# A change to a kernel

A Trainium2 kernel in Tile. Each change is traced through the code before it is run; then its result is given, and at the end why.

## The inputs

From the reference program:

~~~python
D_MODEL = 1024
BATCH = 1
SEQ = 256
DEPTH = 1
D_MIX = D_MODEL
ATTN_HEADS = 8
ATTN_HD = 64
ATTN_W = ATTN_HEADS * ATTN_HD
MOBA_BLOCK = 256
MOBA_TOPK = 3
Q_BLOCK = 128
REC_HEADS = 4
REC_DK = 128
REC_DV = 128
REC_W = REC_HEADS * REC_DK
REC_VW = REC_HEADS * REC_DV
REC_CHUNK = 64
PEER_HEADS = 8
PEER_NKEYS = 128
PEER_N = PEER_NKEYS * PEER_NKEYS
PEER_DKEY = 256
PEER_TOPK = 16
PEER_TOKEN_BLOCK = 128
NORM_EPS = 1e-6
IN_WIDTHS = [ATTN_W, ATTN_W, ATTN_W, REC_W, REC_W, REC_VW, REC_VW]
IN_COLS = sum(IN_WIDTHS)
IN_SPLITS = [int(c) for c in np.cumsum(IN_WIDTHS)[:-1]]
kernel_name = 'hymba_moba_hgrn2_peer_block'
_drawn_inputs = setup_inputs
def setup_inputs(seed: int = 0) -> dict:
    key = jax.random.key(seed)
    ks = jax.random.split(key, 12)
    nrm = jax.random.normal
    x = nrm(ks[0], (BATCH, SEQ, D_MODEL), jnp.float32)
    norm1_g = 1.0 + 0.05 * nrm(ks[1], (DEPTH, D_MODEL), jnp.float32)
    w_in = nrm(ks[2], (DEPTH, D_MODEL, IN_COLS), jnp.float32) * D_MODEL ** -0.5
    rec_lb_logits = 0.5 * nrm(ks[3], (DEPTH + 1, REC_W), jnp.float32)
    rec_norm_g = 1.0 + 0.05 * nrm(ks[4], (DEPTH, REC_VW), jnp.float32)
    w_out = nrm(ks[5], (DEPTH, D_MIX, D_MODEL), jnp.float32) * D_MIX ** -0.5
    norm2_g = 1.0 + 0.05 * nrm(ks[6], (DEPTH, D_MODEL), jnp.float32)
    peer_wq = nrm(ks[7], (DEPTH, D_MODEL, PEER_HEADS * PEER_DKEY), jnp.float32) * D_MODEL ** -0.5
    peer_subkeys = nrm(ks[8], (DEPTH, PEER_HEADS, 2, PEER_NKEYS, PEER_DKEY // 2), jnp.float32) * (PEER_DKEY // 2) ** -0.5
    peer_u = nrm(ks[9], (DEPTH, PEER_N, D_MODEL), jnp.float32) * D_MODEL ** -0.5
    peer_v = 0.1 * nrm(ks[10], (DEPTH, PEER_N, D_MODEL), jnp.float32)
    normf_g = 1.0 + 0.05 * nrm(ks[11], (D_MODEL,), jnp.float32)
    return {'x': x, 'norm1_g': norm1_g, 'w_in': w_in, 'rec_lb_logits': rec_lb_logits,
            'rec_norm_g': rec_norm_g, 'w_out': w_out, 'norm2_g': norm2_g, 'peer_wq': peer_wq,
            'peer_subkeys': peer_subkeys, 'peer_u': peer_u, 'peer_v': peer_v, 'normf_g': normf_g}
def setup_inputs(seed=0):
    import zlib
    import numpy as np
    out = dict(_drawn_inputs(seed))
    spreads = {}
    factors = {'rec_lb_logits': 2.678, 'rec_norm_g': 2.937, 'norm2_g': 4.997}
    for name, (base, spread) in spreads.items():
        noise = np.random.default_rng([zlib.crc32(name.encode()), seed]).standard_normal(out[name].shape)
        drawn = base * np.exp(spread * noise) if base else spread * noise
        out[name] = __import__('jax').numpy.asarray(drawn.astype(out[name].dtype))
    for name, factor in factors.items():
        out[name] = (out[name] * factor).astype(out[name].dtype)
    return out
~~~

## The kernel

This version passes the check below. Parts that the changes do not touch are left out, as marked.

~~~python
from contextlib import ExitStack
import numpy as np
import concourse.bass as bass
import concourse.tile as tile
from concourse import mybir
from concourse._compat import with_exitstack
F32 = mybir.dt.float32
F32R = mybir.dt.float32r
F16 = mybir.dt.float16
I32 = mybir.dt.int32
U32 = mybir.dt.uint32
AF = mybir.ActivationFunctionType
OP = mybir.AluOpType
AX = mybir.AxisListType
PSUM = bass.MemoryType.PSUM
T = 256
D = 1024
EPS = 1e-6
# ... lines 19 to 32 stand in the diff
    psH = ctx.enter_context(tc.tile_pool(name="psH", bufs=2, space=PSUM))
    psG = ctx.enter_context(tc.tile_pool(name="psG", bufs=2, space=PSUM))
    pre_cm = tc.tile_pool(name="pre", bufs=1)
    pre = pre_cm.__enter__()
    ctx.enter_context(tc.manual_schedule())
    def dump(name, ap):
        if name in dbg:
            nc.sync.dma_start(dbg[name], ap)
    def bank(pool, name):
        return pool.tile([128, 512], F32, name=name, tag=pool.name)
    units = ([w_in[i] for i in range(14)] + [w_out[i] for i in range(4)] + [wq[i] for i in range(8)]
             + [pu[i] for i in range(64)] + [pv[i] for i in range(64)])
# ... lines 45 to 75 stand in the diff
    nc.gpsimd.dma_start(recgt, bass.AP(tensor=recg.tensor, offset=recg.offset, ap=[[0, 128], [1, 512]]))
    ones = pre.tile([128, 128], F32)
    nc.gpsimd.memset(ones, 1.0)
    epst = perm.tile([128, 1], F32)
    nc.gpsimd.memset(epst, EPS)
    kp = pre.tile([128, 128], I32)
    nc.gpsimd.iota(kp, pattern=[[1, 128]], base=0, channel_multiplier=-1)
    negd = pre.tile([128, 384], F32)
    nc.gpsimd.iota(negd[:, 0:128], pattern=[[1, 128]], base=0, channel_multiplier=-1,
# ... lines 85 to 92 stand in the diff
    rowt = pre.tile([128, 32], I32)
    nc.gpsimd.iota(rowt, pattern=[[0, 32]], base=0, channel_multiplier=1)
    rmask = pre.tile([128, 16, 64], F32, tag="D", bufs=2)
    nc.gpsimd.memset(rmask, 1.0)
# ... lines 97 to 110 stand in the diff
        nc.scalar.activation(xTt, xTt, AF.Square)
# ... lines 112 to 126 stand in the diff
        lv = lo.rearrange("p (c n) -> p c n", c=8)
        for dc in range(8):
            nc.tensor.matmul(p, hv[:, dc], xh[:, dc], start=(dc == 0), stop=False)
            nc.tensor.matmul(p, hv[:, dc], xl[:, dc], start=False, stop=False)
        for dc in range(8):
            nc.tensor.matmul(p, lv[:, dc], xh[:, dc], start=False, stop=(dc == 7))
    def mm_row(s, j, acc, xh, xl):
        h, lo = HL.pop(s)
        hv = h.rearrange("p (c n) -> p c n", c=2)
        lv = lo.rearrange("p (c n) -> p c n", c=2)
        for w, terms in ((hv, (xh, xl)), (lv, (xh,))):
            for c in range(2):
                dc = 2 * j + c
                for tt in range(2):
                    for xx in terms:
# ... lines 142 to 170 stand in the diff
        nc.vector.tensor_scalar(m, negd, 0.0, NEG, op0=OP.is_gt, op1=OP.mult)
        nc.vector.tensor_add(negd, negd, m)
        nc.vector.tensor_single_scalar(rowt, rowt, 31, op=OP.bitwise_and)
        xo = pre.tile([128, 32], I32, name="xo")
        nc.vector.tensor_tensor(xo, rowt, colt, op=OP.bitwise_xor)
        gt = pre.tile([128, 32], I32, name="gt")
        nc.vector.tensor_tensor(gt, colt, rowt, op=OP.is_gt)
        nc.vector.tensor_tensor(eye, colt, rowt, op=OP.is_equal)
# ... lines 179 to 194 stand in the diff
    cum = pre.tile(B4, F32)
# ... lines 196 to 214 stand in the diff
        nc.scalar.activation(sg, qq[:, h], AF.Sigmoid)
        PS["sg", h] = sg
    def ev_q2(h):
        nc.vector.tensor_mul(qq[:, h], qq[:, h], PS.pop(("sg", h)))
    def scan():
        nc.vector.tensor_scalar(lf, lf, 0.0, None, op0=OP.min)
        f2 = "p a b -> p (a b)"
        nc.vector.tensor_tensor_scan(cum.rearrange(f2), rmask.rearrange(f2), lf.rearrange(f2), 0.0,
                                     op0=OP.mult, op1=OP.add)
        dump("cum", cum)
# ... lines 225 to 231 stand in the diff
        if m == 1:
            nc.vector.tensor_copy(tv[:, :, 0:1], kv[:, :, 0:1])
            nc.vector.tensor_mul(tv[:, :, 1:2], qv[:, :, 1:2], lv_view(ft, 1)[:, :, 1:2])
            return
# ... lines 236 to 244 stand in the diff
        p = bank(psG, "pl")
        PS["lv", m] = p
        pw = p[:, 0:256].rearrange("p (i h t) -> p i h t", i=2, h=4)
        for i in range(2):
            for j in range(4):
                c = slice(i * 128 + j * 32, i * 128 + j * 32 + 32)
                for h in range(4):
                    nc.tensor.matmul(pw[j * 32:j * 32 + 32, i, h], a[:, h, c], b[:, h, c], start=True, stop=True,
                                     tile_position=(0, j * 32))
    accv = acc.rearrange("p i h t -> p (i h) t")
    def small_sel(m):
        p = PS.pop(("lv", m))[:, 0:256].rearrange("p (g t) -> p g t", t=32)
        if m == 0:
            nc.vector.tensor_mul(accv, p, eye[:, None, :].to_broadcast([128, 8, 32]))
# ... lines 259 to 275 stand in the diff
        nc.vector.tensor_mul(tq, pr, qq)
        TT["k"], TT["q"], TT["e"] = tk, tq, e
    PD = {}
    def mid_mm():
        for i in range(2):
            PD[i] = bank(psA, "pD")
        t = TT[32]
# ... lines 283 to 293 left out
    def cross_scale():
# ... lines 295 to 297 left out
    def cross_mm():
# ... lines 299 to 303 left out
    def assemble():
        for i in range(2):
            pv_ = PD[i].rearrange("p (h t) -> p h t", h=4)
            for b in range(2):
                s0 = 64 * b
                nc.scalar.copy(ST[s0:s0 + 32, i, :, s0 + 32:s0 + 64], pv_[s0:s0 + 32, :, s0 + 32:s0 + 64])
            nc.scalar.copy(ST[0:64, i, :, 64:128], pv_[0:64, :, 64:128])
# ... lines 311 to 327 stand in the diff
            PS["o", tt] = p
            for h in range(4):
                c = slice(h * 128, h * 128 + 128)
                if tt == 0:
                    nc.tensor.matmul(p[:, c], ST[:, 0, h], vr[:, 0, c], start=True, stop=True)
                else:
                    nc.tensor.matmul(p[:, c], ST[:, 2, h], vr[:, 0, c], start=True, stop=False)
# ... lines 335 to 369 stand in the diff
    SB = perm.tile([128, 8, 384], F32, tag="hn")
    mx = pre.tile([128, 2, 8], F32)
    sm = pre.tile([128, 2, 8], F32)
    def ev_qa(j, ps):
        nc.vector.scalar_tensor_tensor(qa[:, j], ps[:, 0:T], 0.125, rbc, op0=OP.mult, op1=OP.mult)
    def ev_ka(j, ps):
        nc.vector.tensor_mul(ka[:, j], ps[:, 0:T], rbc)
    def att_s(tt, h0, n):
# ... lines 378 to 385 left out
    def att_bias(tt, h0, n):
# ... lines 387 to 393 left out
    def att_max(tt):
# ... lines 395 to 397 left out
    def att_exp(tt, h):
        c = slice(0, 128) if tt == 0 else slice(128, 384)
        nc.scalar.activation(SB[:, h, c], SB[:, h, c], AF.Exp, bias=mx[:, tt, h:h + 1],
                             accum_out=sm[:, tt, h:h + 1])
    PTs = []
    def att_tr(g):
        p = bank(psG, "pt2")
        pw = p.rearrange("p (c t) -> p c t", c=4)
# ... lines 406 to 413 left out
        if g % 2 == 0:
            PTs.append(pre.tile([128, 2, 4, 128], F32, name="PT", tag="tq", bufs=3))
# ... lines 416 to 418 left out
    def att_pv():
        for tt in range(2):
            p = bank(psG, "pv")
            PS["pv", tt] = p
            for h in range(8):
                c = slice(h * 64, h * 64 + 64)
                if tt == 0:
                    nc.tensor.matmul(p[:, c], pt_of(h), va[:, 0, c], start=True, stop=True)
                else:
# ... lines 428 to 485 stand in the diff
    st = {"last": 0, "acc": 0.0, "T": 0}
    def run_bg(s, budget):
        st["acc"] = min(st["acc"] + budget, 2 * budget)
        while bg and st["acc"] > 0 and s >= st["last"] + bg[0][1]:
            cost, _, f, a = bg.pop(0)
            f(*a)
            st["acc"] -= cost
            st["last"] = s
    def open_big():
        pre_cm.__exit__(None, None, None)
        bigp = ctx.enter_context(tc.tile_pool(name="bigp", bufs=1))
        big = bigp.tile([128, 128 - NA, T], F32, name="bigB")
        flat = big.rearrange("p c t -> p (c t)")
        PS["mid"] = tc.tile_pool(name="mid", bufs=1)
        mid = PS["mid"].__enter__()
        def cut(a, n, dt=F32):
            v = flat[:, (a - NA) * T:(a - NA + n) * T]
            return v if dt == F32 else v.bitcast(dt)
        PS["bigB"] = big
        PS["hg"] = cut(16, 8).rearrange("p (c t) -> p c t", c=8)
        PS["hgH"] = mid.tile([128, 8, T], F32R, name="hgH")
        PS["hgL"] = mid.tile([128, 8, T], F32R, name="hgL")
        PS["EQ"] = cut(64, 16, F16).rearrange("p (r n) -> p r n", r=2)
        PS["JC"] = cut(80, 4, F16).rearrange("p (g k j) -> p g k j", g=8, k=16)
        PS["jk"] = cut(48, 4)
        PS["rbc"] = cut(52, 1)
        PS["sk"] = cut(40, 8).rearrange("p (c n) -> p c n", c=16)
        PS["qp"] = cut(24, 16).rearrange("p (c t) -> p c t", c=16)
        PS["V"] = cut(84, 2).rearrange("p (i h c k) -> p i h c k", i=2, h=8, c=2)
        PS["IX"] = cut(86, 2, U32).rearrange("p (i h c k) -> p i h c k", i=2, h=8, c=2)
        PS["IXF"] = cut(88, 1, F16).rearrange("p (i h c k) -> p i h c k", i=2, h=8, c=2)
        PS["C"] = cut(90, 4).rearrange("p (i h k) -> p i h k", i=2, h=8)
        PS["SV"] = cut(94, 1).rearrange("p (i h k) -> p i h k", i=2, h=8)
        PS["PX"] = cut(95, 1, U32).rearrange("p (i h k) -> p i h k", i=2, h=8)
        PS["dec"] = cut(96, 8, F16).rearrange("p (r n) -> p r n", r=16)
        PS["I12"] = cut(104, 2).rearrange("p (r n) -> p r n", r=2)
        PS["S2"] = cut(106, 2).rearrange("p (r n) -> p r n", r=4)
        PS["SC"] = cut(112, 16).rearrange("p (i h c n) -> p i h c n", i=2, h=8, c=2)
    def open_a():
        PS["mid"].__exit__(None, None, None)
        ap = ctx.enter_context(tc.tile_pool(name="bigpa", bufs=1))
        PS["bigA"] = ap.tile([128, NA, T], F32, name="bigA")
    def chunk(c):
        return PS["bigA"][:, c] if c < NA else PS["bigB"][:, c - NA]
    def chunks(a, b):
        if a < min(b, NA):
            yield a, min(b, NA), PS["bigA"][:, a:min(b, NA)]
        if max(a, NA) < b:
# ... lines 534 to 553 stand in the diff
                       allow_small_or_imprecise_dtypes=True)
    HN = {}
    def norm2_b():
        for tt in range(2):
            nc.scalar.activation(PS["jk"], hT[:, tt], AF.Square, accum_out=ss2[:, tt:tt + 1])
        nc.scalar.activation(ss2, ss2, AF.Sqrt, bias=epst, scale=1.0 / D)
# ... lines 560 to 562 left out
        for tt in range(2):
# ... lines 564 to 567 left out
    def norm2_d(a):
        hg = PS["hg"]
        nc.vector.tensor_mul(hg[:, a:a + 4], hg[:, a:a + 4], PS["rbc"][:, None, :].to_broadcast([128, 4, T]))
# ... lines 571 to 574 left out
    def ev_qp(j, p):
# ... lines 576 to 582 left out
    def scores(h):
        p = bank(psG, "psc")
        pw = p.rearrange("p (i c n) -> p i c n", i=2, c=2)
        for tt in range(2):
# ... lines 587 to 598 left out
    RT = {}
    def routing():
# ... lines 601 to 651 left out
        def gates():
            sv = SV.rearrange("p i h k -> p (i h) k")
            nc.vector.tensor_sub(ge, sv, sv[:, :, 0:1].to_broadcast([128, 16, 16]))
            nc.scalar.activation(ge, ge, AF.Exp)
        def gates2():
            nc.vector.tensor_reduce(gs, ge, axis=AX.X, op=OP.add)
            nc.vector.reciprocal(gs, gs)
# ... lines 659 to 672 stand in the diff
                for r in range(2):
# ... lines 674 to 684 stand in the diff
                bg.append((0.7, 0, topk, (SV[:, tt, h], PX[:, tt, h], C[:, tt, h], PS["S2"][:, h % 4, 0:64])))
        bg.append((4.5, 0, decode, ()))
        bg.append((0.4, 0, gates, ()))
        for which in range(2):
            for tt in range(2):
                bg.append((2.2, 0, look1, (which, tt)))
                bg.append((2.2, 0, look2, (which, tt)))
                bg.append((1.5, 0, look3, (which, tt)))
# ... lines 693 to 716 stand in the diff
            C = st["C"]
            for a, b, v in chunks(0, C):
                nc.vector.tensor_mul(v[:, :, t0:t0 + 4], pw[:, a:b], v[:, :, t0:t0 + 4])
# ... lines 720 to 725 stand in the diff
        if t < T:
            nc.scalar.activation(big[:, t:T], p[:, t:T], AF.Gelu)
        if t > 0:
            tmp = wp.tile([128, T], F32, name="tmp", tag="wh")
            nc.scalar.activation(tmp[:, 0:t], p[:, 0:t], AF.Gelu)
            nc.vector.tensor_mul(big[:, 0:t], tmp[:, 0:t], big[:, 0:t])
        st["C"] = c + 1
    WS = {}
    def wsplit(c):
# ... lines 735 to 738 left out
        nc.scalar.copy(wh, chunk(c))
        nc.vector.tensor_sub(wl, chunk(c), wh.bitcast(F32))
        WS[c] = (wh, wl)
    def tail():
        pool = perm.tile([128, 3, D], F32, name="fin", tag="hn")
# ... lines 744 to 777 stand in the diff
            n = ORD[g]
            if n in ("f", "q", "qa", "ka"):
                p = bank(psH, "pp")
                mm_col(s, p[:, 0:T], XH, XL)
# ... lines 782 to 788 stand in the diff
                mm_row(s, j, PS[n], XH, XL)
        elif s < S_WQ:
# ... lines 791 to 818 stand in the diff
            wsplit(0)
            tail()
        if s >= S_V:
            wsplit(s - S_V + 1)
        pe(s)
        for f, a in hooks.pop(s, []):
            f(*a)
        if S_WQ + 2 < s < S_U:
            run_bg(s, 1.1)
# ... lines 828 to 836 stand in the diff
    X = np.asarray(x)[0]
    W = np.asarray(w_in)[0]
    qa, ka, va, qr, fr, ir, gr = [W[:, i * 512:(i + 1) * 512] for i in range(7)]
    def col(w):
        n = w.shape[1] // 256
# ... lines 842 to 849 stand in the diff
        "xT": c(X.T.reshape(8, 128, 256).transpose(1, 0, 2)),
        "x": c(X.reshape(2, 128, 1024).transpose(1, 0, 2)),
        "lbl": c(np.asarray(rec_lb_logits).reshape(2, 4, 128).transpose(2, 0, 1)),
        "recg": c(np.asarray(rec_norm_g).reshape(512)),
        "g1": c(np.asarray(norm1_g).reshape(8, 128).T),
        "g2": c(np.asarray(norm2_g).reshape(8, 128).T),
# ... lines 856 to 860 left out
def kernel(**inputs):
# ... lines 862 to 865 left out
    for name, a in layouts(**inputs).items():
        arrays["in_" + name] = a
        args.append(nc.dram_tensor("in_" + name, a.shape, mybir.dt.from_np(a.dtype), kind="ExternalInput").ap())
    args.append(nc.dram_tensor("out_0", (128, 2, D), F32, kind="ExternalOutput").ap())
# ... lines 870 to 874 left out
~~~

## The check

Each version is built for the chip and then run in the instruction-level simulator with its race detector on. The run must end, and the outputs must be finite and agree with the reference within bounds. A version can fail by a data race, a semaphore race, a deadlock, NaN or inf, wrong values, a read of memory that it has not written, or a refusal by the build. The simulator fills memory that was never written with NaN and refuses most reads of bytes that still belong to an earlier tile. Tile gives a tile its slot at its first write; tiles of one tag take their slots in the order in which the code first writes them, while other ready work may be reordered; a deadlock over slots is found when the kernel is built. The race detector takes semaphore waits and drains, with what follows from them, as order. Queue order serves between TensorE's matmuls and transposes, except in the row-tile case below; on another engine it does not order a compute instruction's write after an earlier compute instruction's read, whatever the distance. It also counts as data races, when nothing orders them, two engines on one PSUM bank and 32-partition quadrant, reads included; two matmuls from different row tiles of one tiling mode into one bank and quadrant; and two Pool instructions in which different Q7 cores both read or both write the same 16 partitions, the cores being counted from each operand's start partition. A wait on an engine's compute instruction covers its earlier compute instructions. Most reads of SBUF or PSUM bytes last written under another tensor's name are refused, padding included.

## Change 1, to the kernel above

~~~diff
--- before.py
+++ after.py
@@ -19,14 +19,15 @@
 NEG = -1e30
 GS = 1024.0
 NA = 16
+TAILN = 3
 @with_exitstack
 def block_kernel(ctx: ExitStack, tc: tile.TileContext, xT, x, lbl, recg, g1, g2, gf, skT,
                  w_in, w_out, wq, pu, pv, out, dbg=None, last_step=None):
     nc = tc.nc
     dbg = dbg or {}
     perm = ctx.enter_context(tc.tile_pool(name="perm", bufs=1))
-    rawp = ctx.enter_context(tc.tile_pool(name="rawp", bufs=3))
-    splp = ctx.enter_context(tc.tile_pool(name="splp", bufs=3))
+    rawp = ctx.enter_context(tc.tile_pool(name="rawp", bufs=4))
+    splp = ctx.enter_context(tc.tile_pool(name="splp", bufs=4))
     wp = ctx.enter_context(tc.tile_pool(name="wp", bufs=2))
     dram = ctx.enter_context(tc.tile_pool(name="dram", bufs=1, space=bass.MemoryType.DRAM))
     psA = ctx.enter_context(tc.tile_pool(name="psA", bufs=4, space=PSUM))
@@ -45,31 +46,31 @@
     S_OUT, S_WQ, S_U, S_V = 28, 36, 52, 180
     NS = 2 * len(units)
     raws, HL = {}, {}
-    def load(i):
-        if i < len(units):
-            r = rawp.tile([128, 2048], F32, name="raw")
-            raws[i] = r
-            nc.sync.dma_start(r, units[i])
+    def load(s):
+        if s < NS:
+            r = rawp.tile([128, 1024], F32, name="raw")
+            raws[s] = r
+            nc.sync.dma_start(r, units[s // 2][:, (s % 2) * 1024:(s % 2 + 1) * 1024])
     def split(s):
         if s >= NS:
             return
-        r = raws[s // 2][:, (s % 2) * 1024:(s % 2 + 1) * 1024]
+        r = raws.pop(s)
         h = splp.tile([128, 1024], F32R, name="sh")
         lo = splp.tile([128, 1024], F32R, name="sl")
         nc.scalar.copy(h, r)
         nc.vector.tensor_sub(lo, r, h.bitcast(F32))
         HL[s] = (h, lo)
-        if s % 2 == 1:
-            load(s // 2 + 3)
+        load(s + 4)
+    lbt = perm.tile([128, 2, 4], F32)
+    nc.scalar.dma_start(lbt, lbl)
+    g1t = perm.tile([128, 8], F32)
+    nc.scalar.dma_start(g1t, g1)
     xTt = pre.tile([128, 8, T], F32, tag="xt")
-    nc.sync.dma_start(xTt[:, 0:4], xT[:, 0:4])
-    nc.sync.dma_start(xTt[:, 4:8], xT[:, 4:8])
-    g1t = perm.tile([128, 8], F32)
-    nc.gpsimd.dma_start(g1t, g1)
-    for i in range(3):
+    nc.sync.dma_start(xTt[:, 0:2], xT[:, 0:2])
+    nc.sync.dma_start(xTt[:, 2:5], xT[:, 2:5])
+    nc.sync.dma_start(xTt[:, 5:8], xT[:, 5:8])
+    for i in range(4):
         load(i)
-    lbt = perm.tile([128, 2, 4], F32)
-    nc.gpsimd.dma_start(lbt, lbl)
     g2t = perm.tile([128, 8], F32)
     nc.gpsimd.dma_start(g2t, g2)
     recgt = pre.tile([128, 512], F32)
@@ -85,8 +86,8 @@
                    allow_small_or_imprecise_dtypes=True)
     nc.gpsimd.iota(negd[:, 128:384], pattern=[[1, 256]], base=-128, channel_multiplier=-1,
                    allow_small_or_imprecise_dtypes=True)
-    iota16 = perm.tile([128, 128], F16)
-    nc.gpsimd.iota(iota16, pattern=[[1, 128]], base=0, channel_multiplier=0,
+    iotaR = perm.tile([128, 128, 4], F16)
+    nc.gpsimd.iota(iotaR, pattern=[[1, 128], [0, 4]], base=0, channel_multiplier=0,
                    allow_small_or_imprecise_dtypes=True)
     colt = pre.tile([128, 32], I32)
     nc.gpsimd.iota(colt, pattern=[[1, 32]], base=0, channel_multiplier=0)
@@ -97,14 +98,26 @@
     nc.gpsimd.memset(rmask[:, :, 0:1], 0.0)
     ST = pre.tile([128, 3, 4, 128], F32)
     nc.gpsimd.memset(ST, 0.0)
-    xg = pre.tile([128, 8, T], F32, tag="b0")
+    lb = perm.tile([128, 4], F32)
+    oml = perm.tile([128, 4], F32)
+    lbm = perm.tile([128, 4], F32)
+    lbe = perm.tile([128, 2, 4], F32)
+    nc.vector.tensor_max(lbm, lbt[:, 0], lbt[:, 1])
+    nc.vector.tensor_sub(lbe, lbt, lbm[:, None, :].to_broadcast([128, 2, 4]))
+    nc.scalar.activation(lbe, lbe, AF.Exp)
     XH = pre.tile([128, 8, T], F32R)
     XL = pre.tile([128, 8, T], F32R)
-    for a in range(0, 8, 4):
-        for dc in range(a, a + 4):
-            nc.vector.tensor_scalar(xg[:, dc], xTt[:, dc], g1t[:, dc:dc + 1], None, op0=OP.mult)
-        nc.scalar.copy(XH[:, a:a + 4], xg[:, a:a + 4])
-        nc.vector.tensor_sub(XL[:, a:a + 4], xg[:, a:a + 4], XH[:, a:a + 4].bitcast(F32))
+    for dc in range(8):
+        g = g1t[:, dc:dc + 1]
+        nc.scalar.activation(XH[:, dc], xTt[:, dc], AF.Copy, scale=g)
+        nc.vector.scalar_tensor_tensor(XL[:, dc], xTt[:, dc], g, XH[:, dc].bitcast(F32), op0=OP.mult, op1=OP.subtract)
+        if dc == 1:
+            split(0)
+    def lower_bound():
+        nc.vector.tensor_add(lbm, lbe[:, 0], lbe[:, 1])
+        nc.vector.reciprocal(lbm, lbm)
+        nc.vector.tensor_mul(lb, lbe[:, 0], lbm)
+        nc.vector.tensor_scalar(oml, lb, -1.0, 1.0, op0=OP.mult, op1=OP.add)
     rbc = pre.tile([128, T], F32)
     rst = perm.tile([128, 2], F32)
     def norm1():
@@ -112,15 +125,14 @@
         p = bank(psG, "pn")
         for dc in range(8):
             nc.tensor.matmul(p[:, 0:T], ones, xTt[:, dc], start=(dc == 0), stop=(dc == 7))
-        p2 = bank(psG, "pn2")
-        for tt in range(2):
-            for dc in range(8):
-                nc.tensor.matmul(p2[:, tt:tt + 1], xTt[:, dc, tt * 128:(tt + 1) * 128], ones[:, 0:1],
-                                 start=(dc == 0), stop=(dc == 7))
         nc.scalar.activation(rbc, p[:, 0:T], AF.Sqrt, bias=epst, scale=1.0 / D)
-        nc.scalar.activation(rst, p2[:, 0:2], AF.Sqrt, bias=epst, scale=1.0 / D)
         nc.vector.reciprocal(rbc, rbc)
-        nc.vector.reciprocal(rst, rst)
+    def norm1_t():
+        p = bank(psG, "pn2")
+        for tt in range(2):
+            nc.tensor.transpose(p[:, tt * 128:(tt + 1) * 128], rbc[:, tt * 128:(tt + 1) * 128], ident)
+        for tt in range(2):
+            nc.scalar.copy(rst[:, tt:tt + 1], p[:, tt * 128:tt * 128 + 1])
     def mm_col(s, p, xh, xl):
         h, lo = HL.pop(s)
         hv = h.rearrange("p (c n) -> p c n", c=8)
@@ -142,29 +154,32 @@
                         nc.tensor.matmul(acc[tt], xx[:, dc, tt * 128:(tt + 1) * 128], w[:, c],
                                          start=(dc == 0 and w is hv and xx is xh),
                                          stop=(dc == 7 and w is lv))
-    def mm_acc(s, lh, ll, acc, first, last):
-        h, lo = HL.pop(s)
-        for tt in range(2):
-            a = lh[:, tt * 128:(tt + 1) * 128]
-            b = ll[:, tt * 128:(tt + 1) * 128]
-            for dh in range(2):
-                c = slice(dh * 512, dh * 512 + 512)
-                nc.tensor.matmul(acc[2 * tt + dh], a, h[:, c], start=first, stop=False)
-            for dh in range(2):
-                c = slice(dh * 512, dh * 512 + 512)
-                nc.tensor.matmul(acc[2 * tt + dh], b, h[:, c], start=False, stop=False)
-            for dh in range(2):
-                c = slice(dh * 512, dh * 512 + 512)
-                nc.tensor.matmul(acc[2 * tt + dh], a, lo[:, c], start=False, stop=last)
-    hooks = {}
+    def mm_acc(items, acc, after=None):
+        hl = [HL.pop(it[0]) for it in items]
+        for tt in range(2):
+            for (s, lh, ll, first, last), (h, lo) in zip(items, hl):
+                a = lh[:, tt * 128:(tt + 1) * 128]
+                b = ll[:, tt * 128:(tt + 1) * 128]
+                for dh in range(2):
+                    c = slice(dh * 512, dh * 512 + 512)
+                    nc.tensor.matmul(acc[2 * tt + dh], a, h[:, c], start=first, stop=False)
+                for dh in range(2):
+                    c = slice(dh * 512, dh * 512 + 512)
+                    nc.tensor.matmul(acc[2 * tt + dh], b, h[:, c], start=False, stop=False)
+                for dh in range(2):
+                    c = slice(dh * 512, dh * 512 + 512)
+                    nc.tensor.matmul(acc[2 * tt + dh], a, lo[:, c], start=False, stop=last)
+            if after:
+                after(tt)
+    early, hooks = {}, {}
+    def ev(s, f, *a):
+        early.setdefault(s, []).append((f, a))
     def at(s, f, *a):
         hooks.setdefault(s, []).append((f, a))
     PS = {}
     ident = perm.tile([128, 128], F32)
     eye = pre.tile([128, 32], F32)
     lvl = pre.tile([128, 5, 32], I32)
-    lb = perm.tile([128, 4], F32)
-    oml = perm.tile([128, 4], F32)
     def consts():
         nc.vector.tensor_scalar(ident, kp, 0.0, None, op0=OP.is_equal)
         m = pre.tile([128, 384], F32, name="cm", tag="D", bufs=2)
@@ -179,16 +194,6 @@
         nc.vector.tensor_tensor(xo, xo, gt, op=OP.mult)
         for i in range(5):
             nc.vector.tensor_scalar(lvl[:, i], xo, float(2 ** i), None, op0=OP.is_ge)
-    def lower_bound():
-        m = perm.tile([128, 4], F32, name="lbm")
-        e = perm.tile([128, 2, 4], F32, name="lbe")
-        nc.vector.tensor_max(m, lbt[:, 0], lbt[:, 1])
-        nc.vector.tensor_sub(e, lbt, m[:, None, :].to_broadcast([128, 2, 4]))
-        nc.scalar.activation(e, e, AF.Exp)
-        nc.vector.tensor_add(m, e[:, 0], e[:, 1])
-        nc.vector.reciprocal(m, m)
-        nc.vector.tensor_mul(lb, e[:, 0], m)
-        nc.vector.tensor_scalar(oml, lb, -1.0, 1.0, op0=OP.mult, op1=OP.add)
     B4 = [128, 4, T]
     ft = pre.tile(B4, F32)
     lf = pre.tile(B4, F32)
@@ -196,19 +201,18 @@
     kk = pre.tile(B4, F32)
     qq = pre.tile(B4, F32)
     vr = pre.tile([128, 2, 512], F32)
-    gg = pre.tile([128, 2, 512], F32)
     mix = pre.tile([128, 2, D], F32)
-    MH = pre.tile([128, 8, T], F32R, tag="b0")
+    MH = pre.tile([128, 8, T], F32R)
     ML = pre.tile([128, 8, T], F32R, tag="xt")
     acc = pre.tile([128, 2, 4, 32], F32)
     def ev_f(h):
         nc.vector.tensor_mul(ft[:, h], PS.pop(h)[:, 0:T], rbc)
         nc.scalar.activation(ft[:, h], ft[:, h], AF.Sigmoid)
-    def gate_f():
-        for h in range(4):
-            nc.scalar.activation(ft[:, h], ft[:, h], AF.Identity, bias=lb[:, h:h + 1], scale=oml[:, h:h + 1])
+    def gate_f(h):
+        nc.vector.tensor_scalar(ft[:, h], ft[:, h], oml[:, h:h + 1], lb[:, h:h + 1], op0=OP.mult, op1=OP.add)
+    def gate_l():
         nc.scalar.activation(lf, ft, AF.Ln)
-        nc.scalar.activation(kk, ft, AF.Identity, bias=ones[:, 0:1], scale=-1.0)
+        nc.vector.tensor_scalar(kk, ft, -1.0, 1.0, op0=OP.mult, op1=OP.add)
     def ev_q(h):
         nc.vector.tensor_mul(qq[:, h], PS.pop(4 + h)[:, 0:T], rbc)
         sg = pre.tile([128, T], F32, name="sg", bufs=2)
@@ -225,7 +229,7 @@
     TT = {}
     def lv_view(ap, m):
         return ap.rearrange("p h (n w) -> p (h n) w", w=2 * m)
-    def lv_build(m):
+    def lv_build0(m):
         t = pre.tile(B4, F32, name="tq", bufs=3)
         TT[m] = t
         tv, kv, qv = lv_view(t, m), lv_view(kk, m), lv_view(qq, m)
@@ -236,9 +240,13 @@
         d = pre.tile(B4, F32, name="dd", tag="D", bufs=2)
         dv, cv = lv_view(d, m), lv_view(cum, m)
         nb = 4 * T // (2 * m)
-        nc.vector.tensor_sub(dv, cv, cv[:, :, m - 1:m].to_broadcast([128, nb, 2 * m]))
+        nc.gpsimd.tensor_sub(dv, cv, cv[:, :, m - 1:m].to_broadcast([128, nb, 2 * m]))
         nc.scalar.activation(dv[:, :, 0:m], dv[:, :, 0:m], AF.Exp, scale=-1.0)
         nc.scalar.activation(dv[:, :, m:2 * m], dv[:, :, m:2 * m], AF.Exp)
+        TT[m, "d"] = d
+    def lv_build(m):
+        t, d = TT[m], TT[m, "d"]
+        dv, tv, kv, qv = lv_view(d, m), lv_view(t, m), lv_view(kk, m), lv_view(qq, m)
         nc.vector.tensor_mul(tv[:, :, 0:m], dv[:, :, 0:m], kv[:, :, 0:m])
         nc.vector.tensor_mul(tv[:, :, m:2 * m], dv[:, :, m:2 * m], qv[:, :, m:2 * m])
     def small_mm(m, a, b):
@@ -259,17 +267,20 @@
         else:
             i = {1: 0, 2: 1, 4: 2, 8: 3, 16: 4}[m]
             nc.vector.copy_predicated(accv, lvl[:, i][:, None, :].to_broadcast([128, 8, 32]), p)
-    def big_build():
+    def big_build0():
         ce = cum.rearrange("p h (n w) -> p (h n) w", w=64)
         d = pre.tile(B4, F32, name="dd", tag="D", bufs=2)
         dv = d.rearrange("p h (n w) -> p (h n) w", w=64)
-        nc.vector.tensor_sub(dv, cum.rearrange("p h (n w) -> p (h n) w", w=64),
+        nc.gpsimd.tensor_sub(dv, cum.rearrange("p h (n w) -> p (h n) w", w=64),
                              ce[:, :, 63:64].to_broadcast([128, 16, 64]))
         nc.scalar.activation(d, d, AF.Exp, scale=-1.0)
         e = pre.tile([128, 16], F32, name="etot")
         nc.scalar.activation(e, ce[:, :, 63], AF.Exp)
         pr = pre.tile(B4, F32, name="dd2", tag="D", bufs=2)
         nc.scalar.activation(pr, cum, AF.Exp)
+        TT["big"] = d, pr, e
+    def big_build():
+        d, pr, e = TT["big"]
         tk = pre.tile(B4, F32, name="tk", tag="tq", bufs=3)
         tq = pre.tile(B4, F32, name="tqq", tag="tq", bufs=3)
         nc.vector.tensor_mul(tk, d, kk)
@@ -311,17 +322,18 @@
             for j in range(4):
                 nc.gpsimd.tensor_copy(ST[j * 32:j * 32 + 32, i, :, j * 32:j * 32 + 32],
                                       acc[j * 32:j * 32 + 32, i])
+    def assemble2():
         nc.scalar.copy(ST[:, 2], PD[2].rearrange("p (h t) -> p h t", h=4))
         dump("ST", ST)
     def ev_row(dst, accs):
         for tt in range(2):
             nc.scalar.activation(dst[:, tt], accs[tt], AF.Identity, scale=rst[:, tt:tt + 1])
-    def ev_g():
-        for tt in range(2):
-            sg = pre.tile([128, 512], F32, name="sgg", bufs=2)
-            nc.scalar.activation(sg, PS["g"][tt], AF.Sigmoid, scale=rst[:, tt:tt + 1])
-            nc.vector.scalar_tensor_tensor(gg[:, tt], PS["g"][tt], rst[:, tt:tt + 1], sg, op0=OP.mult, op1=OP.mult)
-            nc.vector.tensor_mul(gg[:, tt], gg[:, tt], recgt)
+    def ev_g(tt):
+        sg = pre.tile([128, 512], F32, name="sgg", bufs=2)
+        nc.scalar.activation(sg, PS["g"][tt], AF.Sigmoid, scale=rst[:, tt:tt + 1])
+        nc.vector.tensor_mul(oo[:, tt], oo[:, tt], sg)
+        nc.vector.scalar_tensor_tensor(mix[:, tt, 512:1024], PS["g"][tt], rst[:, tt:tt + 1], oo[:, tt],
+                                       op0=OP.mult, op1=OP.mult)
     def rec_o():
         for tt in range(2):
             p = bank(psG, "po")
@@ -335,35 +347,31 @@
                     nc.tensor.matmul(p[:, c], ST[:, 1, h], vr[:, 1, c], start=False, stop=True)
     oss = pre.tile([128, 2, 4], F32)
     oo = pre.tile([128, 2, 512], F32)
-    def rec_ss():
-        for tt in range(2):
-            nc.scalar.copy(oo[:, tt], PS.pop(("o", tt)))
-            jk = pre.tile([128, 512], F32, name="jk", tag="sgg", bufs=2)
-            nc.vector.tensor_mul(jk, oo[:, tt], oo[:, tt])
-            nc.vector.tensor_reduce(oss[:, tt], jk.rearrange("p (h d) -> p h d", h=4), axis=AX.X, op=OP.add)
+    def rec_ss(tt):
+        nc.scalar.copy(oo[:, tt], PS.pop(("o", tt)))
+        jk = pre.tile([128, 512], F32, name="jk", tag="sgg", bufs=2)
+        nc.vector.tensor_mul(jk, oo[:, tt], oo[:, tt])
+        nc.vector.tensor_reduce(oss[:, tt], jk.rearrange("p (h d) -> p h d", h=4), axis=AX.X, op=OP.add)
     def rec_r():
         nc.scalar.activation(oss, oss, AF.Sqrt, bias=epst, scale=1.0 / 128)
         nc.vector.reciprocal(oss, oss)
-    def rec_mix():
-        for tt in range(2):
-            for h in range(4):
-                c = slice(h * 128, h * 128 + 128)
-                nc.vector.scalar_tensor_tensor(mix[:, tt, 512 + h * 128:640 + h * 128], oo[:, tt, c],
-                                               oss[:, tt, h:h + 1], gg[:, tt, c], op0=OP.mult, op1=OP.mult)
-    def mixT(part):
-        for tt in range(2):
-            p = bank(psG, "pt")
-            pw = p.rearrange("p (c t) -> p c t", c=4)
-            for c in range(4):
-                k0 = part * 512 + c * 128
-                nc.tensor.transpose(pw[:, c], mix[:, tt, k0:k0 + 128], ident)
-            PS["mt", tt] = pw
-    def mixT_ev(part):
-        for tt in range(2):
-            pw = PS.pop(("mt", tt))
-            a = (slice(None), slice(part * 4, part * 4 + 4), slice(tt * 128, tt * 128 + 128))
-            nc.scalar.copy(MH[a], pw)
-            nc.vector.tensor_sub(ML[a], pw, MH[a].bitcast(F32))
+    def rec_mix(tt):
+        for h in range(4):
+            c = slice(h * 128, h * 128 + 128)
+            nc.vector.scalar_tensor_tensor(oo[:, tt, c], oo[:, tt, c], oss[:, tt, h:h + 1], recgt[:, c],
+                                           op0=OP.mult, op1=OP.mult)
+    def mixT(part, tt):
+        p = bank(psG, "pt")
+        pw = p.rearrange("p (c t) -> p c t", c=4)
+        for c in range(4):
+            k0 = part * 512 + c * 128
+            nc.tensor.transpose(pw[:, c], mix[:, tt, k0:k0 + 128], ident)
+        PS["mt", tt] = pw
+    def mixT_ev(part, tt):
+        pw = PS.pop(("mt", tt))
+        a = (slice(None), slice(part * 4, part * 4 + 4), slice(tt * 128, tt * 128 + 128))
+        nc.scalar.copy(MH[a], pw)
+        nc.vector.tensor_sub(ML[a], pw, MH[a].bitcast(F32))
     qa = pre.tile(B4, F32)
     ka = pre.tile(B4, F32)
     va = pre.tile([128, 2, 512], F32)
@@ -428,58 +436,66 @@
                     for kt in range(2):
                         nc.tensor.matmul(p[:, c], pt_of(8 + 2 * h + kt), va[:, kt, c], start=(kt == 0),
                                          stop=(kt == 1))
-    def att_norm():
-        nc.vector.reciprocal(sm, sm)
-        for tt in range(2):
+    def att_norm(tt):
+            nc.vector.reciprocal(sm[:, tt], sm[:, tt])
             nc.vector.tensor_mul(mix[:, tt, 0:512].rearrange("p (h d) -> p h d", h=8),
                                  PS.pop(("pv", tt)).rearrange("p (h d) -> p h d", h=8),
                                  sm[:, tt, :, None].to_broadcast([128, 8, 64]))
-    at(0, norm1)
+    at(0, lower_bound)
     at(0, consts)
-    at(0, lower_bound)
+    at(1, norm1)
+    at(6, norm1_t)
     for h in range(4):
-        at(h + 1, ev_f, h)
-        at(h + 5, ev_q, h)
-        at(h + 6, ev_q2, h)
-    at(6, gate_f)
-    at(7, scan)
-    at(10, small_mm, 0, kk, qq)
-    for i, m in enumerate((1, 2, 4, 8, 16)):
+        ev(max(h + 1, 2), ev_f, h)
+        at(h + 2, gate_f, h)
+        ev(h + 5, ev_q, h)
+        at(h + 5, ev_q2, h)
+    at(8, gate_l)
+    at(9, scan)
+    at(9, lv_build0, 1)
+    at(9, small_mm, 0, kk, qq)
+    LV = (1, 2, 4, 8, 16, 32)
+    for i, m in enumerate(LV[1:]):
+        at(9 + i, lv_build0, m)
         at(10 + i, lv_build, m)
-        at(11 + i, lambda m=m: small_mm(m, TT[m], TT[m]))
-        at(11 + i, small_sel, (0, 1, 2, 4, 8)[i])
-    at(15, lv_build, 32)
-    at(16, small_sel, 16)
-    at(16, big_build)
-    at(17, mid_mm)
-    at(17, cross_scale)
-    at(18, cross_mm)
-    at(18, assemble)
+    for i, m in enumerate(LV[:5]):
+        at(10 + i, lambda m=m: small_mm(m, TT[m], TT[m]))
+        at(10 + i, small_sel, (0, 1, 2, 4, 8)[i])
+    at(15, small_sel, 16)
+    at(14, big_build0)
+    at(15, big_build)
+    at(16, mid_mm)
+    at(16, cross_scale)
+    at(17, cross_mm)
+    at(17, assemble)
+    at(18, assemble2)
     s_parts = [(0, 0, 4), (0, 1, 4), (1, 0, 2), (1, 1, 2), (1, 4, 2), (1, 5, 2)]
     for i in range(0, 6, 2):
         for a in s_parts[i:i + 2]:
-            at(18 + i // 2, att_s, *a)
-            at(19 + i // 2, att_bias, *a)
-    at(20, att_max, 0)
-    at(21, att_max, 1)
+            at(17 + i // 2, att_s, *a)
+            at(18 + i // 2, att_bias, *a)
+    at(19, att_max, 0)
+    at(20, att_max, 1)
     for h in range(8):
-        at(22, att_exp, 0, h)
-        at(22 + h // 4, att_exp, 1, h)
-    at(20, lambda: ev_row(vr, PS["i"]))
-    at(21, rec_o)
-    at(22, rec_ss)
+        at(20 + h // 4, att_exp, 0, h)
+        at(21 + h // 3, att_exp, 1, h)
+    ev(20, lambda: ev_row(vr, PS["i"]))
+    at(20, rec_o)
+    at(21, rec_ss, 0)
+    at(21, rec_ss, 1)
+    at(24, rec_r)
     for g in range(6):
-        at(23 + g // 2, att_tr, g)
-    at(24, ev_g)
-    at(24, rec_r)
-    at(25, rec_mix)
-    at(26, mixT, 1)
-    at(27, mixT_ev, 1)
-    at(28, lambda: ev_row(va, PS["v"]))
-    at(29, att_pv)
-    at(30, att_norm)
-    at(30, mixT, 0)
-    at(31, mixT_ev, 0)
+        at(22 + g // 2, att_tr, g)
+    ev(24, lambda: ev_row(va, PS["v"]))
+    at(25, att_pv)
+    for tt in range(2):
+        at(26, att_norm, tt)
+        at(25 + tt, rec_mix, tt)
+        at(27, mixT, 0, tt)
+        ev(28, mixT_ev, 0, tt)
+        ev(28, ev_g, tt)
+        at(29, mixT, 1, tt)
+        ev(30, mixT_ev, 1, tt)
     hT = perm.tile([128, 2, D], F32, tag="hslot")
     nc.gpsimd.dma_start(hT, x)
     bg = []
@@ -534,20 +550,22 @@
             yield max(a, NA), b, PS["bigB"][:, max(a, NA) - NA:b - NA]
     ss2 = perm.tile([128, 2], F32)
     h_keep = dram.tile([128, 2, D], F32)
-    def norm2():
+    def norm2(tt):
         hg, hgH, hgL = PS["hg"], PS["hgH"], PS["hgL"]
-        for tt in range(2):
-            for dh in range(2):
-                c = slice(dh * 512, dh * 512 + 512)
-                nc.vector.tensor_add(hT[:, tt, c], PS["w"][2 * tt + dh], hT[:, tt, c])
-                p = bank(psG if dh else psH, "pt3")
-                pw = p.rearrange("p (c t) -> p c t", c=4)
-                for k in range(4):
-                    nc.tensor.transpose(pw[:, k], hT[:, tt, dh * 512 + k * 128:dh * 512 + (k + 1) * 128], ident)
-                a = (slice(None), slice(dh * 4, dh * 4 + 4), slice(tt * 128, tt * 128 + 128))
-                nc.vector.tensor_mul(hg[a], pw, g2t[:, dh * 4:dh * 4 + 4, None].to_broadcast([128, 4, 128]))
-                nc.scalar.copy(hgH[a], hg[a])
-                nc.vector.tensor_sub(hgL[a], hg[a], hgH[a].bitcast(F32))
+        blk = []
+        for dh in range(2):
+            c = slice(dh * 512, dh * 512 + 512)
+            nc.vector.tensor_add(hT[:, tt, c], PS["w"][2 * tt + dh], hT[:, tt, c])
+        for dh in range(2):
+            p = bank(psG if dh else psH, "pt3")
+            pw = p.rearrange("p (c t) -> p c t", c=4)
+            for k in range(4):
+                nc.tensor.transpose(pw[:, k], hT[:, tt, dh * 512 + k * 128:dh * 512 + (k + 1) * 128], ident)
+            a = (slice(None), slice(dh * 4, dh * 4 + 4), slice(tt * 128, tt * 128 + 128))
+            nc.vector.tensor_mul(hg[a], pw, g2t[:, dh * 4:dh * 4 + 4, None].to_broadcast([128, 4, 128]))
+            nc.scalar.copy(hgH[a], hg[a])
+            nc.vector.tensor_sub(hgL[a], hg[a], hgH[a].bitcast(F32))
+    def norm2_s():
         nc.gpsimd.dma_start(h_keep, hT)
         nc.gpsimd.dma_start(PS["sk"], skT)
         nc.gpsimd.iota(PS["JC"], pattern=[[0, 8], [0, 16], [1, 16]], base=0, channel_multiplier=0,
@@ -659,14 +677,11 @@
             nc.vector.tensor_scalar(gs, gs, GS, None, op0=OP.mult)
             nc.vector.tensor_mul(ge, ge, gs[:, :, None].to_broadcast([128, 16, 16]))
         def slots():
-            rt = perm.tile([128, 2560], F32, name="rt", tag="hslot")
-            RT["rt"] = rt
-            RT["i"] = rt[:, 0:512].rearrange("p (r t) -> p r t", r=2)
-            RT["g"] = rt[:, 512:768]
-            RT["lo"] = rt[:, 768:1024]
+            rt = perm.tile([128, 4096], F16, name="rt", tag="hslot")
+            RT["i"] = rt[:, 0:512]
+            RT["gh"], RT["gl"] = rt[:, 512:768], rt[:, 768:1024]
             for q in range(2):
-                RT["oh", q] = rt[:, 1024 + 768 * q:1792 + 768 * q].bitcast(F16).rearrange(
-                    "p (k r n) -> p k r n", k=4, r=3)
+                RT["oh", q] = rt[:, 1024 + 1536 * q:2560 + 1536 * q].rearrange("p (r n k) -> p r n k", r=3, k=4)
             p = bank(psG, "psl")
             p2 = bank(psG, "psl2")
             for tt in range(2):
@@ -674,11 +689,9 @@
                     nc.tensor.transpose(p[:, r * 256 + tt * 128:r * 256 + tt * 128 + 128],
                                         PS["I12"][:, r, tt * 128:(tt + 1) * 128], ident)
                 nc.tensor.transpose(p2[:, tt * 128:tt * 128 + 128], gm[:, tt * 128:(tt + 1) * 128], ident)
-            nc.scalar.copy(rt[:, 0:512], p)
-            nc.scalar.copy(RT["g"], p2[:, 0:256])
-            g16 = RT["oh", 0].rearrange("p k r n -> p (k r n)")[:, 0:256]
-            nc.scalar.copy(g16, RT["g"])
-            nc.vector.tensor_sub(RT["lo"], RT["g"], g16)
+            nc.scalar.copy(RT["i"], p)
+            nc.scalar.copy(RT["gh"], p2[:, 0:256])
+            nc.vector.tensor_sub(RT["gl"], p2[:, 0:256], RT["gh"])
         for tt in range(2):
             bg.append((1.0, 0, cand, (tt,)))
             for h in range(8):
@@ -693,24 +706,8 @@
         bg.append((1.0, 0, gates2, ()))
         bg.append((0.4, 1, slots, ()))
         for q in range(66):
-            bg.append((1.85, 1 if q < 3 else 0, group, (q,)))
+            bg.append((2.05, 1 if q < 3 else 0, group, (q,)))
     def group(q):
-        if q < 64:
-            oh = RT["oh", q % 2]
-            for k in range(4):
-                t = 4 * q + k
-                i1, i2 = RT["i"][:, 0, t:t + 1], RT["i"][:, 1, t:t + 1]
-                nc.vector.tensor_scalar(oh[:, k, 0], iota16, i1, RT["g"][:, t:t + 1], op0=OP.is_equal, op1=OP.mult)
-                nc.vector.tensor_scalar(oh[:, k, 1], iota16, i1, RT["lo"][:, t:t + 1], op0=OP.is_equal, op1=OP.mult)
-                nc.vector.tensor_scalar(oh[:, k, 2], iota16, i2, None, op0=OP.is_equal)
-        if 0 <= q - 1 < 64:
-            oh = RT["oh", (q - 1) % 2]
-            p = bank(psG, "pg")
-            PS["G", q - 1] = p
-            pw = p.rearrange("p (k n) -> p k n", k=4)
-            for k in range(4):
-                nc.tensor.matmul(pw[:, k], oh[:, k, 0], oh[:, k, 2], start=True, stop=False)
-                nc.tensor.matmul(pw[:, k], oh[:, k, 1], oh[:, k, 2], start=False, stop=True)
         if 0 <= q - 2 < 64:
             pw = PS.pop(("G", q - 2)).rearrange("p (k n) -> p n k", k=4)
             t0 = 4 * (q - 2)
@@ -720,6 +717,23 @@
             for a, b, v in chunks(C, 128):
                 nc.scalar.copy(v[:, :, t0:t0 + 4], pw[:, a:b])
             st["T"] = t0 + 4
+        if 0 <= q - 1 < 64:
+            oh = RT["oh", (q - 1) % 2]
+            p = bank(psA, "pg")
+            PS["G", q - 1] = p
+            pw = p.rearrange("p (k n) -> p k n", k=4)
+            for k in range(4):
+                nc.tensor.matmul(pw[:, k], oh[:, 0, :, k], oh[:, 2, :, k], start=True, stop=False)
+                nc.tensor.matmul(pw[:, k], oh[:, 1, :, k], oh[:, 2, :, k], start=False, stop=True)
+        if q < 64:
+            oh = RT["oh", q % 2]
+            t = slice(4 * q, 4 * q + 4)
+            def bc(v):
+                return v[:, None, :].to_broadcast([128, 128, 4])
+            nc.vector.tensor_tensor(oh[:, 0], iotaR, bc(RT["i"][:, 4 * q:4 * q + 4]), op=OP.is_equal)
+            nc.vector.tensor_tensor(oh[:, 2], iotaR, bc(RT["i"][:, 256 + 4 * q:260 + 4 * q]), op=OP.is_equal)
+            nc.vector.tensor_tensor(oh[:, 1], oh[:, 0], bc(RT["gl"][:, t]), op=OP.mult)
+            nc.vector.tensor_tensor(oh[:, 0], oh[:, 0], bc(RT["gh"][:, t]), op=OP.mult)
     def act(c, p):
         assert c < 64 or RT
         big, t = chunk(c), st["T"]
@@ -744,34 +758,32 @@
         HN["fin"] = pool
         nc.gpsimd.dma_start(pool[:, 0:2], h_keep)
         nc.gpsimd.dma_start(pool[:, 2], bass.AP(tensor=gf.tensor, offset=gf.offset, ap=[[0, 128], [1, D]]))
-    def finish():
+    def finish(tt):
         y, gft = HN["fin"][:, 0:2], HN["fin"][:, 2]
-        for tt in range(2):
-            for dh in range(2):
-                c = slice(dh * 512, dh * 512 + 512)
-                nc.vector.scalar_tensor_tensor(y[:, tt, c], PS["y"][2 * tt + dh], 1.0 / GS, y[:, tt, c],
-                                               op0=OP.mult, op1=OP.add)
-            jk = PS["bigA"][:, 0:4].rearrange("p a b -> p (a b)")
-            nc.scalar.activation(jk, y[:, tt], AF.Square, accum_out=ss2[:, tt:tt + 1])
-            nc.scalar.activation(ss2[:, tt:tt + 1], ss2[:, tt:tt + 1], AF.Sqrt, bias=epst, scale=1.0 / D)
-            nc.vector.reciprocal(ss2[:, tt:tt + 1], ss2[:, tt:tt + 1])
-            for dh in range(2):
-                c = slice(dh * 512, dh * 512 + 512)
-                nc.vector.scalar_tensor_tensor(y[:, tt, c], y[:, tt, c], ss2[:, tt:tt + 1], gft[:, c],
-                                               op0=OP.mult, op1=OP.mult)
-                nc.sync.dma_start(out[:, tt, c], y[:, tt, c])
-    at(S_WQ - 1, open_big)
-    at(S_WQ - 1, norm2)
+        for dh in range(2):
+            c = slice(dh * 512, dh * 512 + 512)
+            nc.vector.scalar_tensor_tensor(y[:, tt, c], PS["y"][2 * tt + dh], 1.0 / GS, y[:, tt, c],
+                                           op0=OP.mult, op1=OP.add)
+        jk = PS["bigA"][:, 0:4].rearrange("p a b -> p (a b)")
+        r = ss2[:, tt:tt + 1]
+        nc.scalar.activation(jk, y[:, tt], AF.Square, accum_out=r)
+        nc.scalar.activation(r, r, AF.Sqrt, bias=epst, scale=1.0 / D)
+        nc.vector.reciprocal(r, r)
+        for dh in range(2):
+            c = slice(dh * 512, dh * 512 + 512)
+            nc.vector.scalar_tensor_tensor(y[:, tt, c], y[:, tt, c], r, gft[:, c], op0=OP.mult, op1=OP.mult)
+            nc.sync.dma_start(out[:, tt, c], y[:, tt, c])
     at(S_WQ, norm2_b)
     at(S_WQ, norm2_c)
     at(S_WQ + 1, norm2_d, 0)
     at(S_WQ + 2, norm2_d, 4)
     for h in range(8):
         at(S_WQ + 2 + 2 * h, scores, h)
-    split(0)
+    LEAD = 3
     split(1)
-    ORD = ["f", "q", "qa", "ka", "i", "g", "v"]
-    KC = [4, 5, 6, 7, 0, 1, 2, 3]
+    split(2)
+    ORD = ["f", "q", "qa", "ka", "i", "v", "g"]
+    KC = range(8)
     def pe(s):
         if s < S_OUT:
             g, j = divmod(s, 4)
@@ -782,7 +794,7 @@
                 if n in ("f", "q"):
                     PS[s] = p
                 else:
-                    at(s + 1, ev_qa if n == "qa" else ev_ka, j, p)
+                    ev(s + 1, ev_qa if n == "qa" else ev_ka, j, p)
             else:
                 if j == 0:
                     PS[n] = [bank(psA, "pa") for _ in range(2)]
@@ -791,28 +803,41 @@
             j = s - S_OUT
             if j == 0:
                 PS["w"] = [bank(psA, "pw") for _ in range(4)]
-            mm_acc(s, MH[:, KC[j]], ML[:, KC[j]], PS["w"], j == 0, j == 7)
+            def item(k):
+                return S_OUT + k, MH[:, k], ML[:, k], k == 0, k == 7
+            if j < 8 - TAILN:
+                mm_acc([item(j)], PS["w"])
+            elif j == 7:
+                def after(tt):
+                    if tt == 0:
+                        open_big()
+                    norm2(tt)
+                mm_acc([item(k) for k in range(8 - TAILN, 8)], PS["w"], after)
+                norm2_s()
         elif s < S_U:
             p = bank(psH, "pq")
             mm_col(s, p[:, 0:T], PS["hgH"], PS["hgL"])
-            hooks.setdefault(s + 1, []).insert(0, (ev_qp, (s - S_WQ, p)))
+            ev(s + 1, ev_qp, s - S_WQ, p)
         elif s < S_V:
             p = bank(psH, "pu")
             mm_col(s, p[:, 0:T], HN["H"], HN["L"])
-            hooks.setdefault(s + 1, []).insert(0, (act, (s - S_U, p)))
+            ev(s + 1, act, s - S_U, p)
         else:
             c = s - S_V
             if c == 0:
                 PS["y"] = [bank(psA, "py") for _ in range(4)]
-            mm_acc(s, *WS.pop(c), PS["y"], c == 0, c == 127)
+            if c < 127:
+                mm_acc([(s, *WS.pop(c), c == 0, False)], PS["y"])
+            else:
+                mm_acc([(s, *WS.pop(c), False, True)], PS["y"], finish)
     end = NS if last_step is None else last_step
     for s in range(end):
-        split(s + 2)
         if s == S_U:
             open_a()
+        for f, a in early.pop(s, []):
+            f(*a)
+        split(s + LEAD)
         if s == S_V:
-            f, a = hooks[s].pop(0)
-            f(*a)
             while bg:
                 _, _, f, a = bg.pop(0)
                 f(*a)
@@ -828,9 +853,9 @@
         elif S_U <= s < S_V:
             run_bg(s, 1.3)
             if not bg and "done" not in st:
-                st["done"] = s
-    if end == NS:
-        finish()
+                st["done"] = s - S_U
+    if dbg is not None and "done" in st:
+        print("routing done at", st["done"])
 def layouts(x, norm1_g, w_in, rec_lb_logits, rec_norm_g, w_out, norm2_g, peer_wq, peer_subkeys,
             peer_u, peer_v, normf_g):
     c = np.ascontiguousarray
@@ -842,8 +867,8 @@
         return w.reshape(8, 128, n, 2, 128).transpose(2, 1, 3, 0, 4).reshape(n, 128, 2048)
     def row(w):
         return w.reshape(2, 4, 128, 512).transpose(0, 2, 1, 3).reshape(2, 128, 2048)
-    wi = np.concatenate([col(fr), col(qr), col(qa), col(ka), row(ir), row(gr), row(va)], axis=0)
-    wo = np.asarray(w_out)[0].reshape(4, 2, 128, 1024).transpose(0, 2, 1, 3).reshape(4, 128, 2048)[[2, 3, 0, 1]]
+    wi = np.concatenate([col(fr), col(qr), col(qa), col(ka), row(ir), row(va), row(gr)], axis=0)
+    wo = np.asarray(w_out)[0].reshape(4, 2, 128, 1024).transpose(0, 2, 1, 3).reshape(4, 128, 2048)
     pu = np.asarray(peer_u)[0].reshape(128, 64, 2, 8, 128).transpose(1, 4, 2, 3, 0).reshape(64, 128, 2048)
     pv = np.asarray(peer_v)[0].reshape(128, 64, 2, 1024).transpose(1, 0, 2, 3).reshape(64, 128, 2048)
     return {
~~~

### Trace

1. Hunks in order.
- Pools: TAILN = 3. rawp and splp go from 3 to 4 slots. A raw tile now holds one half unit of 4 KiB.
- Loads: `load(s)` is per step, and `split` pops its raw tile and then calls `load(s + 4)`. lbt and g1t move to the scalar queue. xT comes in three pieces.
- iota16 becomes iotaR [128,128,4] F16.
- xg is removed, and XH/XL are built per dc. split(0) sits inside that loop. The lower bound is split into two parts.
- norm1 loses its second matmul group. norm1_t transposes rbc.
- `mm_acc` takes a list of items with tt outermost and an `after` callback. A dictionary `early` appears.
- gate_f, lv_build0, big_build0 (subtractions on Pool), assemble2, ev_g(tt), rec_ss(tt), rec_mix(tt), mixT(part, tt) are restructured. gg is removed and MH loses tag b0.
- The hook schedule moves. The order of units becomes i, v, g. KC is identity and the w_out permutation is dropped.
- norm2(tt) and norm2_s; rt becomes F16 [128,4096]; group is reversed and uses psA banks.
- finish(tt); LEAD = 3; pe() for w_out holds back the last three steps; the main loop runs early work, then `split(s + LEAD)`, then pe, then hooks.

2. Loads. First writes are raw 0..3. split(0) pops raw 0 and loads 4, whose slot is freed by the two reads of raw 0 just issued. split(1) loads 5 and split(2) loads 6. At the last trips `load` guards s < NS and split returns for s >= NS, so s = 307 loads nothing. Slices `(s % 2) * 1024` cover both halves. This closes.

3. XH/XL. `AF.Copy, scale=g` with a [128,1] pointer scale is ordinary for ACT. The subtraction `(x*g) - XH` has fp32 inputs in SBUF, and each XH[:, dc] is written just before. ACT squares xTt in norm1, now at step 1. The XL reads of xTt come earlier in code order, so Tile adds the write-after-read wait. Closed by tile tracking.

4. norm1 timing. rbc is written by the hook at step 1. pe(0) fills PS[0] in psH, and `ev(max(h + 1, 2), ev_f, h)` puts h = 0 and 1 at step 2. psH has two banks, used by pe(0) and pe(1); pe(2) comes after early work at 2 has evacuated both. norm1_t at 6 uses ident from consts at 0. rst is first read at 20. Column 0 of a transpose of rows that all equal rbc gives rbc for each token. Values hold.

5. Recurrence chain. gate_f(3) at 5 and gate_l at 8 come before scan at 9. lv_build0(1) at 9 with m == 1 returns after writing the tile. lv_build0(2) is queued at 10 before lv_build(2) at 11, as i = 1 gives 9 + i = 10 and, with enumeration over `LV[1:]` starting at 0, m = 2 has lv_build0 at 9 and lv_build at 10. small_mm(1) at 10 reads TT[1] from step 9; small_mm(2) at 11 reads TT[2] from 10. m = 32 is built at 14. The tq tag has three slots: TT[4] is first written at 10 into the fourth use, the slot of TT[1]. The hook order at 10 lists lv_build0(4) before small_mm(1). Is TT[4] written there? lv_build0(4) only calls the tile and writes d; the write of t comes in lv_build(4) at 11, after small_mm(1). Since a slot is given at first write, this closes.

6. D tag, two slots: at each step lv_build0(next) comes before lv_build(current), so two d tiles are live. At 14, lv_build(32) at 10 + 4 is appended before big_build0, whose d and pr take both slots after it. No hold-up there.

7. psA. i takes two banks at 16, PD[0] and PD[1] at the hook of 16. The lines of cross_mm that give PD[2] its pool are left out. v takes banks at 20 after early `ev_row(vr, PS["i"])`, g at 24 after the early ev_row of v, w at 28 after early ev_g. mixT_ev(0) at early 28 writes MH[0:4] before pe(28); MH[4:8] comes at early 30, before its first use at s = 32. Order is sound.

8. w_out tail against splp. Slots are 4 per tag, sh and sl. At s the loop calls `split(s + LEAD)` before pe(s). Running it:
- s = 32 (j = 4): split(35) writes slot 3; pe consumes 32.
- s = 33 (j = 5): split(36) takes the slot of 32, which is freed. `j < 8 - TAILN` is 5 < 5, false, and j is not 7, so pe does nothing. 33 stays in HL.
- s = 34 (j = 6): split(37) needs a fourth-back slot, that of 33. Live are 33, 34, 35, 36, all unread. The readers of 33 are issued only by pe(35).
- s = 35: split(38) needs the slot of 34, then pe(35) issues the matmuls.

9. Does that only stall, or close a cycle? pe(35) on TensorE issues tt = 0 for 33, 34, 35, then `after(0)`, then tt = 1 for the same three. The last readers of h33 are the tt = 1 matmuls. after(0) runs norm2(0): `nc.vector.tensor_add(hT[:, tt, c], PS["w"]...)` followed by `nc.tensor.transpose(pw[:, k], hT...)`. VectorE is in order and has split(37)'s `tensor_sub(lo, r, h...)` ahead of that add. This subtraction waits for ACT's `copy(h, r)` of 37 and for the slot of lo33. Both wait for the tt = 1 matmuls of 33. Those stand behind norm2(0)'s transposes in the TensorE queue, as the Trainium skill's tensor engine page keeps MATMULs in program order. The transposes wait for the add. The loop is: sub(37) → matmul(33, tt=1) → transpose → add → sub(37). The order is held by `tc.manual_schedule()`, which points to program order on each queue. The cycle is closed unless the scheduler moves the add ahead of a blocked split.

10. open_big sits between tt = 0 and tt = 1. It exits pre while tt = 1 still reads MH and ML from pre, and norm2(0) writes hg in bigB over that space. Either the new tile waits for those readers, or the reads hit a closed pool. What the builder does there is not shown, so this is a second, less certain fault.

11. Remaining places. In group, oh layout [r, n, k] with 3*128*4 = 1536 F16 matches the cut, and 1024 + 3072 = 4096 fits. group q multiplies oh[:, 1] from oh[:, 0] before overwriting oh[:, 0]; right. Indices to 127 are exact in F16. "pg" in psA is free once norm2 has read w, and the flush before S_V frees it for py. finish(0) comes between halves at c = 127; no splits follow there, so no cycle arises.

12. Weighing: the slot cycle at s = 34 to 35 follows from 4 slots, LEAD 3 and TAILN 3, and does not depend on timing. The pool closing ahead of MH's readers ranks second. The forecast is a deadlock over the splp slots, found while the kernel is built.

Verdict before the run: it deadlocks (chance of passing: 12 in 100).

### Result

The version deadlocked.

~~~text
DeadlockException: Deadlock detected!
Tile sh_1588 (needed by I-1590, InstTensorCopy from kernel.py::60) is waiting for a slot of tag 'sh' (without tag= or offset=, a tile's tag is its name) of pool 'splp' (bufs=4); all of that tag's slots are held by sh_1528, sh_1546, sh_1564, sh_1582.
Tile raw_1592 (needed by I-1593, InstDMACopy from kernel.py::53) is waiting for a slot of tag 'raw' (without tag= or offset=, a tile's tag is its name) of pool 'rawp' (bufs=4); all of that tag's slots are held by raw_1532, raw_1550, raw_1568, raw_1586.
If the tiles on a line above must be live at the same time, raise bufs= for their tag or give some of them another tag.
  line 895, in kernel: with tile.TileContext(nc) as tc:
~~~

## Trying a fix

Steps 8 and 9 hold: sh_1588 is the tile of `split(37)`, and sh_1528 to sh_1582 are steps 33 to 36; raw_1592 (41) waits behind it. Six live splits will likely not fit SBUF, so `split(37)` and `split(38)` must follow `pe(35)`.

~~~diff
--- before.py
+++ after.py
@@ -837,5 +837,6 @@
         for f, a in early.pop(s, []):
             f(*a)
-        split(s + LEAD)
+        if not S_WQ - TAILN < s < S_WQ:
+            split(s + LEAD)
         if s == S_V:
             while bg:
@@ -847,4 +848,7 @@
             wsplit(s - S_V + 1)
         pe(s)
+        if s == S_WQ - 1:
+            for k in range(S_WQ - TAILN + 1, S_WQ):
+                split(k + LEAD)
         for f, a in hooks.pop(s, []):
             f(*a)
~~~

Steps 33 to 36 fill the four slots, and `pe(35)` reads three of them with no blocked split ahead of the adds in `norm2`. Then 37 and 38 find slots, and 39 takes that of 35. No space is added. The main risk is `open_big` between the halves: bigB must wait for the second half's reads of MH and ML. Those need only the adds and transposes, so no cycle is expected. Hidden races remain possible. Chance of passing: 77 in 100.

The patched version passed the check.

The run confirms that no slot deadlock is left and that `open_big()` between the halves passes; the patched version was not run on a chip. The patch cures the fault for the check, keeping `TAILN`, `LEAD` and the buffer counts. It gives up some of the lead of `split(37)` and `split(38)`, and of the loads of raw tiles 41 and 42 that follow them. That six slots would not fit SBUF was a guess. A `TAILN` of 1, untested, would hold no step back, so the "must" of the try was too strong.

## Why change 1 failed

The message and the code fit the rule that a slot frees only after all its tile's readers. The order of allocation is stated with the check: a tile takes its slot at its first write, and tiles of one tag do so in code order. A first write placed ahead of the old tile's readers can therefore close a cycle.

Before the change `split(s + 2)` took, of three slots, the one of step s - 1, whose matmuls `mm_acc` had already issued at that step.

On a chip. The build stops while the instructions are being ordered, so no program exists and nothing reaches a chip.

The trace in hindsight. Step 8 decided it, and step 9 gave a consistent loop. Step 5 is false twice. "`lv_build0(2)` is queued at 10 before `lv_build(2)` at 11" should be 9 and 10, as the step itself then says. "TT[4] is first written at 10 into the fourth use": it is the third tq tile after TT[1] and TT[2], first written at 11. Step 6 is false in "lv_build0(next) comes before lv_build(current)": at 10 `lv_build(2)` is appended before `lv_build0(4)`. Step 10's doubt is settled for the check: the patched version keeps `open_big()` between the tt halves, so it was no fault there. Step 9 rested in part on a guess about `tc.manual_schedule()`, and step 7 left open the pool that the left-out `cross_mm` uses.

To carry over. When consumers of a rotating pool are held back and batched while a prefetch runs at a fixed lead, count held tiles plus prefetched ones against bufs at each trip. Then see whether the batch's last readers wait on work queued behind the blocked prefetch.
